# A change to a kernel

A Trainium2 kernel in Tile. Each change is traced through the code before it is run; then its result is given, and at the end why.

## The inputs

From the reference program:

~~~python
D_MODEL = 2048
BATCH = 1
SEQ = 512
DEPTH = 1
CHUNK = 64
Q_BLOCK = 128
N_MIXERS = 3
RMS_EPS = 1e-6
SB_HEADS = 16
SB_HEAD_DIM = D_MODEL // SB_HEADS
HG_HEADS = 16
HG_KEY_DIM = D_MODEL // HG_HEADS
HG_VAL_DIM = D_MODEL // HG_HEADS
HG_WIDTH = HG_HEADS * HG_KEY_DIM
MLA_HEADS = 16
MLA_NOPE = 128
MLA_ROPE = 64
MLA_V = 128
MLA_Q_RANK = 768
MLA_KV_RANK = 512
ROPE_THETA = 10000.0
D_FF = 4 * D_MODEL
kernel_name = "hybrid_stickbreak_hgrn2_mla_stream"
_drawn_inputs = setup_inputs
def setup_inputs(seed: int = 0) -> dict:
    key = jax.random.key(seed)
    ks = jax.random.split(key, 20)
    n_sb, n_hg, n_mla = _n_layers_of(0), _n_layers_of(1), _n_layers_of(2)
    def w(k, shape, fan_in):
        return jax.random.normal(k, shape, jnp.float32) * (fan_in ** -0.5)
    def gain(k, shape):
        return 1.0 + 0.02 * jax.random.normal(k, shape, jnp.float32)
    return {
        "x": jax.random.normal(ks[0], (BATCH, SEQ, D_MODEL), jnp.float32),
        "positions": jnp.broadcast_to(jnp.arange(SEQ, dtype=jnp.int32), (BATCH, SEQ)),
        "norm_mix": gain(ks[1], (DEPTH, D_MODEL)),
        "norm_mlp": gain(ks[2], (DEPTH, D_MODEL)),
        "final_norm": gain(ks[3], (D_MODEL,)),
        "sb_w_qkv": w(ks[4], (n_sb, D_MODEL, 3 * SB_HEADS * SB_HEAD_DIM), D_MODEL),
        "sb_w_o": w(ks[5], (n_sb, SB_HEADS * SB_HEAD_DIM, D_MODEL), SB_HEADS * SB_HEAD_DIM),
        "hg_w_in": w(ks[6], (n_hg, D_MODEL, 3 * HG_WIDTH + HG_HEADS * HG_VAL_DIM), D_MODEL),
        "hg_lb_logits": 0.5 * jax.random.normal(ks[7], (DEPTH, HG_WIDTH), jnp.float32),
        "hg_g_norm": gain(ks[8], (n_hg, HG_VAL_DIM)),
        "hg_w_o": w(ks[9], (n_hg, HG_HEADS * HG_VAL_DIM, D_MODEL), HG_HEADS * HG_VAL_DIM),
        "mla_w_dkv": w(ks[10], (n_mla, D_MODEL, MLA_Q_RANK + MLA_KV_RANK + MLA_ROPE), D_MODEL),
        "mla_q_norm": gain(ks[11], (n_mla, MLA_Q_RANK)),
        "mla_kv_norm": gain(ks[12], (n_mla, MLA_KV_RANK)),
        "mla_w_uq": w(ks[13], (n_mla, MLA_Q_RANK, MLA_HEADS * (MLA_NOPE + MLA_ROPE)), MLA_Q_RANK),
        "mla_w_ukv": w(ks[14], (n_mla, MLA_KV_RANK, MLA_HEADS * (MLA_NOPE + MLA_V)), MLA_KV_RANK),
        "mla_w_o": w(ks[15], (n_mla, MLA_HEADS * MLA_V, D_MODEL), MLA_HEADS * MLA_V),
        "mlp_w1": w(ks[16], (DEPTH, D_MODEL, D_FF), D_MODEL),
        "mlp_w2": w(ks[17], (DEPTH, D_FF, D_MODEL), D_FF),
    }
def setup_inputs(seed=0):
    import zlib
    import numpy as np
    out = dict(_drawn_inputs(seed))
    spreads = {}
    factors = {'norm_mix': 3.896, 'norm_mlp': 3.344, 'final_norm': 2.939}
    for name, (base, spread) in spreads.items():
        noise = np.random.default_rng([zlib.crc32(name.encode()), seed]).standard_normal(out[name].shape)
        drawn = base * np.exp(spread * noise) if base else spread * noise
        out[name] = __import__('jax').numpy.asarray(drawn.astype(out[name].dtype))
    for name, factor in factors.items():
        out[name] = (out[name] * factor).astype(out[name].dtype)
    return out
~~~

## The kernel

This version passes the check below.

~~~python
from contextlib import ExitStack
import concourse.bass as bass
import concourse.tile as tile
from concourse import mybir
from concourse._compat import with_exitstack
from concourse.masks import make_identity
F32 = mybir.dt.float32
F32R = mybir.dt.float32r
AF = mybir.ActivationFunctionType
ALU = mybir.AluOpType
PSUM = bass.MemoryType.PSUM
DRAM = bass.MemoryType.DRAM
P = 128
S = 512
D = 2048
DF = 8192
H = 16
NT = S // P
NK = D // P
W = 512
G = 2
EPS = 1e-6
NWARM = 10
class Panel:
    def __init__(self, srcs, nk, acts, weights_still, evac):
        self.srcs = srcs
        self.nk = nk
        self.acts = acts
        self.weights_still = weights_still
        self.evac = evac
@with_exitstack
def trunk_kernel(
    ctx: ExitStack,
    tc: tile.TileContext,
    x: bass.AP,
    x_t: bass.AP,
    g_mix: bass.AP,
    g_mlp: bass.AP,
    g_fin: bass.AP,
    w_qkv: bass.AP,
    w_o: bass.AP,
    w_1: bass.AP,
    w_2: bass.AP,
    out: bass.AP,
):
    nc = tc.nc
    const = ctx.enter_context(tc.tile_pool(name="const", bufs=1))
    tp = ctx.enter_context(tc.tile_pool(name="tp", bufs=60))
    wp = ctx.enter_context(tc.tile_pool(name="wp", bufs=6))
    rp = ctx.enter_context(tc.tile_pool(name="rp", bufs=2))
    acc_a = ctx.enter_context(tc.tile_pool(name="acc_a", bufs=4, space=PSUM))
    dram = ctx.enter_context(tc.tile_pool(name="dram", bufs=1, space=DRAM))
    h_dram = {(tb, n): dram.tile([P, W], F32, name=f"h_{tb}_{n}") for tb in range(NT) for n in range(4)}
    a_dram = {(name, u, i): dram.tile([P, 2, 256], F32, name=f"a{name}_{u}_{i}")
              for name in ("11", "12", "s1", "s4", "s2", "s3", "22") for u in range(DF // 512) for i in range(2)}
    homes = {"more": tp}
    def slot(dt=F32, name="t", pool=None):
        return (pool or tp).tile([P, W], dt, name=name, tag="t")
    def f(ap):
        return ap.bitcast(F32)
    gm = const.tile([P, NK], F32, name="gm")
    gl = const.tile([P, NK], F32, name="gl")
    nc.gpsimd.dma_start(gm, g_mix)
    ones = const.tile([P, P], F32, name="ones")
    nc.vector.memset(ones, 1.0)
    stat = const.tile([P, 64], F32, name="stat")
    nc.scalar.activation(stat[:, 0:1], ones[:, 0:1], AF.Square)
    ident = const.tile([P, P], F32, name="ident")
    make_identity(nc, ident)
    rstd = const.tile([P, NT], F32, name="rstd")
    qs, nqs = stat[:, 12:16], stat[:, 16:20]
    ss_h, ms_h, rho = stat[:, 20:36], stat[:, 36:40], stat[:, 40:44]
    cond, nrho = stat[:, 4:8], stat[:, 8:12]
    ss_f = stat[:, 44:64]
    fin = const.tile([P, 5 * NT], F32, name="fin")
    tmp = const.tile([P, 12], F32, name="tmp")
    def rsqrt(dst, v, t0, t1):
        nc.scalar.activation(t0, v, AF.Sqrt)
        nc.vector.reciprocal(t0, t0)
        nc.vector.tensor_tensor(out=t1, in0=t0, in1=t0, op=ALU.mult)
        nc.vector.tensor_tensor(out=t1, in0=t1, in1=v, op=ALU.mult)
        nc.vector.tensor_scalar(out=t1, in0=t1, scalar1=-0.5, scalar2=1.5, op0=ALU.mult, op1=ALU.add)
        nc.vector.tensor_tensor(out=dst, in0=t0, in1=t1, op=ALU.mult)
    panels, pieces = [], []
    state = {"dma": 0, "split": 0}
    raws, splits = {}, {}
    def add_panel(p):
        panels.append(p)
        p.first_piece = len(pieces)
        for g in range(p.nk // G):
            pieces.append((p, g))
    def halves(i):
        return [slice(j, j + 1) for j in range(G)] if i == 0 else [slice(0, G)]
    def load(n):
        while state["dma"] < min(n, len(pieces)):
            i = state["dma"]
            p, g = pieces[i]
            raw = rp.tile([P, G, W], F32, name="raw", tag="raw")
            at = 0
            for w, r0, c0, width in p.srcs:
                src = w[r0 + g * G * P : r0 + (g + 1) * G * P, c0 : c0 + width]
                src = src.rearrange("(j p) n -> p j n", p=P)
                for js in halves(i):
                    nc.sync.dma_start(raw[:, js, at : at + width], src[:, js, :])
                at += width
            raws[i] = raw
            state["dma"] += 1
    def split(n):
        while state["split"] < min(n, len(pieces)):
            i = state["split"]
            load(i + 1)
            raw = raws.pop(i)
            hi = wp.tile([P, G, W], F32R, name="whi", tag="w")
            lo = wp.tile([P, G, W], F32R, name="wlo", tag="w")
            for js in halves(i):
                nc.scalar.copy(hi[:, js, :], raw[:, js, :])
                nc.vector.tensor_tensor(
                    out=lo[:, js, :], in0=raw[:, js, :], in1=f(hi[:, js, :]), op=ALU.subtract)
            splits[i] = [(hi[:, j, :], lo[:, j, :]) for j in range(G)]
            state["split"] += 1
    def mm3(ps, a, b, start, stop, goes_on=False):
        nc.tensor.matmul(ps, lhsT=a[0], rhs=b[0], start=start, stop=False, skip_group_check=goes_on)
        nc.tensor.matmul(ps, lhsT=a[0], rhs=b[1], start=False, stop=False, skip_group_check=goes_on)
        nc.tensor.matmul(ps, lhsT=a[1], rhs=b[0], start=False, stop=stop, skip_group_check=goes_on)
    def ahead(i):
        split(i + 1)
        load(i + 4)
        split(i + 3)
    def run(p, pool, step=None, steps=1, behind=None):
        banks = [pool.tile([P, W], F32, name=f"acc{b}", tag="acc") for b in range(4)]
        ng = p.nk // G
        for g in range(ng):
            i = p.first_piece + g
            ahead(i)
            if behind and g == ng - 1:
                behind()
            parts = splits.pop(i)
            for b in range(4):
                if step is not None and b % (4 // steps) == 4 // steps - 1:
                    step()
                for j in range(G):
                    k = g * G + j
                    act = p.acts(k)
                    ca = slice(b * P, (b + 1) * P)
                    hi, lo = parts[j]
                    if p.weights_still:
                        a = (hi[:, ca], lo[:, ca])
                        m = act
                    else:
                        a = (act[0][:, ca], act[1][:, ca])
                        m = (hi, lo)
                    mm3(banks[b], a, m, k == 0, k == p.nk - 1)
                if g == ng - 1:
                    p.evac(b, banks[b])
    xT = {}
    o_in = [{} for _ in range(4)]
    qT, kT, vv = {}, {}, {}
    def evac_v(grp):
        def go(tb, ps):
            hi, lo = slot(F32R, "vhi"), slot(F32R, "vlo")
            nc.scalar.activation(hi, ps, AF.Copy, scale=rstd[:, tb : tb + 1])
            nc.vector.scalar_tensor_tensor(
                out=lo, in0=ps, scalar=rstd[:, tb : tb + 1], in1=f(hi), op0=ALU.mult, op1=ALU.subtract)
            vv[grp, tb] = (hi, lo)
        return go
    own = {}
    units = []
    behind = []
    def evac_qk(pair):
        def go(b, ps):
            h = 2 * pair + b % 2
            if b < 2:
                hi, lo = slot(F32R, "qhi"), slot(F32R, "qlo")
                nc.scalar.copy(hi, ps)
                nc.vector.tensor_tensor(out=lo, in0=ps, in1=f(hi), op=ALU.subtract)
                qT[h] = (hi, lo)
            else:
                t, hi, lo = slot(F32, "kt"), slot(F32R, "khi"), slot(F32R, "klo")
                nc.vector.tensor_tensor(out=t, in0=ps, in1=own["rstd_bc"], op=ALU.mult)
                nc.scalar.copy(hi, t)
                nc.vector.tensor_tensor(out=lo, in0=t, in1=f(hi), op=ALU.subtract)
                kT[h] = (hi, lo)
            if b == 3:
                units.extend((hh, qb) for hh in (2 * pair, 2 * pair + 1) for qb in range(NT))
        return go
    hn = {}
    mixes = {}
    half_in = {}
    mixed = {}
    def evac_o(c, q):
        def go(p, m, ps):
            th, nh, sign, last = SINK[p]
            tb, n = 2 * th + m, 2 * q + nh
            if (tb, n) not in hn:
                hn[tb, n] = slot(F32, "h")
                nc.scalar.copy(hn[tb, n], ps)
            else:
                t = hn[tb, n]
                nc.vector.tensor_tensor(out=t, in0=t, in1=ps, op=ALU.add if sign > 0 else ALU.subtract)
            t = hn[tb, n]
            if not last:
                return
            if c == 0:
                nc.gpsimd.dma_start(t, x[tb * P : (tb + 1) * P, n * W : (n + 1) * W], accum_op=ALU.add)
                return
            nc.sync.dma_start(h_dram[tb, n], t)
            if q == 0:
                square_h(tb, n, t)
            if m:
                if q:
                    half_ready(th, n)
                elif p == 6:
                    condition()
                    for nn in range(2):
                        for h in range(2):
                            half_ready(h, nn)
        return go
    def square_h(tb, n, t):
        junk = slot(F32, "junk")
        nc.scalar.activation(junk, t, AF.Square, accum_out=ss_h[:, tb * 4 + n : tb * 4 + n + 1])
    def square_late(tb, n):
        t = slot(F32, "h", homes["more"])
        nc.sync.dma_start(t, h_dram[tb, n])
        nc.scalar.activation(t, t, AF.Square, accum_out=ss_h[:, tb * 4 + n : tb * 4 + n + 1])
    def half_ready(th, n):
        pairs = (2 * n, 2 * n + 1)
        side.append(lambda: scale_h(th, n))
        for kp in pairs:
            side.append(lambda kp=kp: turn_h(th, kp))
        if th == 0:
            for kp in pairs:
                if kp < 4:
                    mixes[kp] = mix_h(kp)
                side.append(mixes[kp % 4][kp // 4])
        elif n < 2:
            side.extend(mixes[kp][5] for kp in pairs)
        else:
            rest = [[mixes[kp - 4][i] for kp in pairs] for i in (2, 3, 4, 6)]
            if n == 3:
                owed[:] = rest
            else:
                ends = [theirs + mine for mine, theirs in zip(rest, owed)]
                side.extend(t for tasks in ends for t in tasks)
    owed = []
    def scaled_split(ps, g, k):
        hi, lo = slot(F32R, "thi"), slot(F32R, "tlo")
        nc.scalar.activation(hi, ps, AF.Copy, scale=g[:, k : k + 1])
        nc.vector.scalar_tensor_tensor(
            out=lo, in0=ps, scalar=g[:, k : k + 1], in1=f(hi), op0=ALU.mult, op1=ALU.subtract)
        return hi, lo
    def condition():
        v = tmp[:, 0:4]
        by_n = ss_h.rearrange("p (b n) -> p b n", n=4)
        nc.vector.tensor_tensor(out=v, in0=by_n[:, :, 0], in1=by_n[:, :, 1], op=ALU.add)
        nc.vector.tensor_scalar(out=v, in0=v, scalar1=2.0 / D, scalar2=EPS, op0=ALU.mult, op1=ALU.add)
        nc.scalar.activation(v, v, AF.Sqrt)
        nc.vector.reciprocal(cond, v)
    def token_scales():
        sums, t0 = tmp[:, 8:12], tmp[:, 4:8]
        nc.vector.tensor_reduce(
            out=sums, in_=ss_h.rearrange("p (b n) -> p b n", n=4), axis=mybir.AxisListType.X, op=ALU.add)
        nc.vector.tensor_scalar(out=ms_h, in0=sums, scalar1=1.0 / D, scalar2=EPS, op0=ALU.mult, op1=ALU.add)
        nc.vector.tensor_tensor(out=t0, in0=cond, in1=cond, op=ALU.mult)
        nc.vector.tensor_tensor(out=t0, in0=t0, in1=ms_h, op=ALU.mult)
        nc.vector.reciprocal(rho, t0)
        nc.vector.tensor_scalar(out=nrho, in0=rho, scalar1=-1.0, scalar2=None, op0=ALU.mult)
    hs = {}
    def scale_h(th, n):
        for tb in (2 * th, 2 * th + 1):
            hs[tb, n] = slot(F32, "hs")
            if n > 1 and tb % 2:
                nc.vector.tensor_scalar(
                    out=hs[tb, n], in0=hn[tb, n], scalar1=cond[:, tb : tb + 1], scalar2=None, op0=ALU.mult)
            else:
                nc.scalar.activation(hs[tb, n], hn[tb, n], AF.Copy, scale=cond[:, tb : tb + 1])
    def turn_h(th, kp):
        n, jj = kp // 2, kp % 2
        tag = "at" if jj else "ot"
        if th == 0:
            tag = "z"
        ps = att_ps.tile([P, 2, 256], F32, name="ht", tag=tag, bufs=2 if tag == "z" else 1)
        for i in range(2):
            c = slice((2 * jj + i) * P, (2 * jj + i + 1) * P)
            for m in range(2):
                nc.tensor.transpose(out=ps[:, i, m * P : (m + 1) * P], in_=hs[2 * th + m, n][:, c], identity=ident)
        t = slot(F32, "hin").rearrange("p (i q) -> p i q", q=256)
        for i in range(2):
            nc.scalar.activation(t[:, i, :], ps[:, i, :], AF.Copy, scale=gl[:, 2 * kp + i : 2 * kp + i + 1])
        half_in[th, kp] = t
    def operand(name):
        pool = homes["more"] if name in ("22h", "22l") else tp
        return slot(F32R, name, pool).rearrange("p (i q) -> p i q", q=256)
    def mix_tasks(blocks, keep):
        got = {}
        def part(name, a):
            hi, lo = operand(name + "h"), operand(name + "l")
            nc.scalar.copy(hi, a)
            nc.vector.tensor_tensor(out=lo, in0=a, in1=f(hi), op=ALU.subtract)
            keep(name, hi, lo)
        def mix(name, a, b, op, over=None):
            got[name] = over if over is not None else slot(F32, "mix").rearrange("p (i q) -> p i q", q=256)
            nc.vector.tensor_tensor(out=got[name], in0=a, in1=b, op=op)
        def s1():
            mix("s1", blocks(1, 0), blocks(1, 1), ALU.subtract)
            part("s1", got["s1"])
        def s4():
            mix("s2", got["s1"], blocks(0, 0), ALU.subtract, got["s1"])
            mix("s4", blocks(0, 1), got["s2"], ALU.add, blocks(0, 1))
            part("s4", got["s4"])
        def s3():
            mix("s3", blocks(0, 0), blocks(1, 0), ALU.subtract)
            part("s3", got["s3"])
        return [lambda: part("11", blocks(0, 0)), lambda: part("12", blocks(0, 1)), s1, s4,
                lambda: part("s2", got["s2"]), s3, lambda: part("22", blocks(1, 1))]
    def mix_h(jp):
        def keep(name, hi, lo):
            mixed.setdefault(name, {})[jp] = (hi, lo)
        return mix_tasks(lambda th, kh: half_in[th, jp + 4 * kh], keep)
    def mix_a(u, done):
        def keep(name, *parts):
            for i, t in enumerate(parts):
                nc.sync.dma_start(a_dram[name, u, i], f(t))
        return mix_tasks(lambda th, kh: done[th, kh], keep)
    def mix_o(g):
        def keep(name, hi, lo):
            mixed.setdefault(name, {})["o", g] = (hi, lo)
        return mix_tasks(lambda th, kh: o_in[g][th, kh], keep)
    def load_a(c, names):
        for name in names:
            for pl in range(2):
                parts = (operand(name + "h"), operand(name + "l"))
                for i, t in enumerate(parts):
                    nc.sync.dma_start(f(t), a_dram[name, 2 * c + pl, i])
                mixed[name][c, pl] = parts
    ORDER = (
        ("11", "a", "x", (0, 1)),
        ("12", "c", "z", None),
        ("s1", "a", "y", "b"),
        ("s4", "b", "y", (0, 1)),
        ("s2", "a", "x", "c"),
        ("s3", "b", "x", None),
        ("22", "a", "x", None),
    )
    FIRST = {"a": (0, 0), "b": (1, 1), "c": (1, 0)}
    class Unit:
        def __init__(self, block, jn, width, evac):
            self.block, self.jn, self.width, self.evac = block, jn, width, evac
            self.raw, self.acc = {}, {}
        def fetch(self, chain):
            for pc in range(2):
                pool, tag = {"a": (homes["r"], "ra"), "b": (homes["r"], "rb"), "c": (rp, "raw")}[chain]
                t = pool.tile([P, self.jn, self.width], F32, name=tag, tag=tag,
                              bufs={"a": 4, "b": 2, "c": 2}[chain])
                nc.sync.dma_start(t, self.block(*FIRST[chain], pc))
                self.raw[chain, pc] = t
    units2 = []
    order = []
    ready = {}
    done = {"split": 0, "run": 0}
    def split2(upto):
        while done["split"] < min(upto, len(order)):
            i = done["split"]
            n, p = order[i]
            u, (_, chain, _, more) = units2[n], ORDER[p]
            parts = []
            for pc in range(2):
                raw = u.raw[chain, pc]
                hi = wp.tile([P, u.jn, u.width], F32R, name="whi", tag="w")
                lo = wp.tile([P, u.jn, u.width], F32R, name="wlo", tag="w")
                nc.scalar.copy(hi, raw)
                nc.vector.tensor_tensor(out=lo, in0=raw, in1=f(hi), op=ALU.subtract)
                parts.append((hi, lo))
                if more == "c" and n <= NO:
                    nc.gpsimd.dma_start(raw, u.block(*FIRST["c"], pc), accum_op=ALU.add)
                elif more == "b" and n == NO:
                    nc.gpsimd.dma_start(raw, u.block(*FIRST["b"], pc), accum_op=ALU.add)
                elif more in ("b", "c"):
                    nc.vector.tensor_tensor(out=raw, in0=raw, in1=u.raw[more, pc], op=ALU.add)
                elif more:
                    nc.gpsimd.dma_start(raw, u.block(*more, pc), accum_op=ALU.add)
            ready[i] = parts
            done["split"] += 1
            for number, chain, ahead_by in ((1 if n == NO else 4, "c", 1), (5, "b", 1), (6, "a", 2)):
                if p == number and n + ahead_by < len(units2):
                    units2[n + ahead_by].fetch(chain)
    side = []
    def run2(count, pools, pace=1, step=None):
        for _ in range(count):
            i = done["run"]
            done["run"] += 1
            un, p = order[i]
            u, still = units2[un], NO <= un < END1
            n = 256 if still else W
            left, _, name, _ = ORDER[p]
            split2(i + 2)
            parts = ready.pop(i)
            fresh = (name, 0) not in u.acc
            for s in range(2):
                if fresh:
                    u.acc[name, s] = pools[name].tile([P, W], F32, name="acc2", tag="acc")
                ps = u.acc[name, s][:, 0:n]
                cs = slice(s * P, (s + 1) * P)
                for j in range(2 * u.jn):
                    hi, lo = (t[:, j % u.jn, :] for t in parts[j // u.jn])
                    ah, al = (t[:, j % 2, :] for t in mixed[left][u.key(j)])
                    start, stop = fresh and j == 0, j == 2 * u.jn - 1
                    if still:
                        mm3(ps, (hi[:, cs], lo[:, cs]), (ah, al), start, stop, True)
                    else:
                        mm3(ps, (ah[:, cs], al[:, cs]), (hi, lo), start, stop, True)
                u.evac(p, s, ps)
                if step:
                    step()
                for _ in range(pace):
                    if side:
                        go = side.pop(0)
                        if go:
                            go()
            if (un, p) in afterwards:
                afterwards[un, p]()
    afterwards = {}
    def evac_1(u):
        got, done = {}, {}
        tasks = mix_a(u, done)
        def tile_of(name):
            if name not in got:
                pool = homes["more"] if name == "y1" else tp
                got[name] = slot(F32, name, pool).rearrange("p (i q) -> p i q", q=256)
            return got[name]
        def store(t, th, kh):
            nc.scalar.activation(t, t, AF.Square)
            done[th, kh] = t
            if (th, kh) == (1, 0):
                side.extend([tasks[2], None, tasks[3], None, None, tasks[4], None, tasks[5], None])
            else:
                side.append(tasks[{(0, 0): 0, (0, 1): 1, (1, 1): 6}[th, kh]])
        def go(p, s, ps):
            if p == 0:
                nc.scalar.copy(tile_of("p1")[:, s, :], ps)
            elif p == 1:
                c = tile_of("p1")
                nc.vector.tensor_tensor(out=c[:, s, :], in0=ps, in1=c[:, s, :], op=ALU.add)
                if s:
                    nc.scalar.activation(c, c, AF.Relu)
                    store(c, 0, 0)
            elif p == 2:
                nc.scalar.copy(tile_of("y1")[:, s, :], ps)
            elif p == 3:
                got["y", s] = ps
            elif p == 4:
                c = tile_of("u2")
                nc.scalar.copy(c[:, s, :], ps)
                nc.vector.tensor_tensor(out=c[:, s, :], in0=got["y", s], in1=c[:, s, :], op=ALU.subtract)
                if s:
                    nc.scalar.activation(c, c, AF.Relu)
                    store(c, 0, 1)
            elif p == 5:
                c = tile_of("y1")
                nc.vector.tensor_tensor(out=c[:, s, :], in0=c[:, s, :], in1=ps, op=ALU.subtract)
                if s:
                    nc.scalar.activation(c, c, AF.Relu)
                    store(c, 1, 1)
            elif p == 6:
                c = tile_of("c21")
                nc.scalar.activation(c[:, s, :], ps, AF.Relu)
                if s:
                    store(c, 1, 0)
        return go
    SINK = ((0, 0, 1, False), (0, 0, 1, True), (1, 1, 1, False), (0, 1, 1, False), (0, 1, -1, True), (1, 1, -1, True),
            (1, 0, 1, True))
    def evac_2(c, q):
        def go(p, m, ps):
            th, nh, sign, last = SINK[p]
            tb, n = 2 * th + m, 2 * q + nh
            t = hn[tb, n]
            by = (rho if sign > 0 else nrho)[:, tb : tb + 1]
            nc.vector.scalar_tensor_tensor(out=t, in0=ps, scalar=by, in1=t, op0=ALU.mult, op1=ALU.add)
            if last and c == NC2 - 1:
                final(tb, n)
        return go
    def final(tb, n):
        t = hn[tb, n]
        ends = 3 if tb < 2 else 2
        at = tb * 5 + (4 if n == ends else n)
        junk = slot(F32, "junk")
        nc.scalar.activation(junk, t, AF.Square, accum_out=ss_f[:, at : at + 1])
        if n != ends:
            nc.gpsimd.tensor_tensor(out=t, in0=t, in1=g_bc[n], op=ALU.mult)
        if n == 5 - ends:
            base = fin[:, tb : tb + 1]
            nc.vector.tensor_reduce(
                out=base, in_=ss_f[:, tb * 5 : tb * 5 + 4], axis=mybir.AxisListType.X, op=ALU.add)
            nc.vector.tensor_scalar(out=base, in0=base, scalar1=1.0 / D, scalar2=EPS, op0=ALU.mult, op1=ALU.add)
        if n == ends:
            finish(tb)
    g_bc = {}
    def load_h(ns):
        for n in ns:
            for tb in range(NT):
                hn[tb, n] = slot(F32, "h")
                nc.sync.dma_start(hn[tb, n], h_dram[tb, n])
    def load_gain():
        for n in range(4):
            g_bc[n] = slot(F32, "gain")
            nc.scalar.dma_start(g_bc[n], g_fin[:, n * W : (n + 1) * W].broadcast_to([P, W]))
            nc.gpsimd.tensor_scalar(out=g_bc[n], in0=g_bc[n], scalar1=-0.5, scalar2=None, op0=ALU.mult)
        nc.vector.memset(ss_f, 0.0)
    def first_weights():
        units2[0].fetch("c")
        split2(1)
    def finish(tb):
        ends = 3 if tb < 2 else 2
        base, v, t0, t1, r = (fin[:, 4 * i + tb : 4 * i + tb + 1] for i in range(5))
        last = ss_f[:, tb * 5 + 4 : tb * 5 + 5]
        nc.scalar.activation(t0, last, AF.Sqrt, scale=1.0 / D, bias=base)
        nc.vector.tensor_scalar(out=v, in0=last, scalar1=1.0 / D, scalar2=base, op0=ALU.mult, op1=ALU.add)
        nc.vector.reciprocal(t0, t0)
        nc.vector.scalar_tensor_tensor(out=t1, in0=t0, scalar=v, in1=t0, op0=ALU.mult, op1=ALU.mult)
        nc.vector.scalar_tensor_tensor(out=r, in0=t1, scalar=-3.0, in1=t0, op0=ALU.add, op1=ALU.mult)
        for n in (ends, 0, 5 - ends, 1):
            y = hn[tb, n]
            if n == ends:
                nc.vector.scalar_tensor_tensor(out=y, in0=y, scalar=r, in1=g_bc[n], op0=ALU.mult, op1=ALU.mult)
            elif n < 2:
                nc.scalar.activation(y, y, AF.Copy, scale=r)
            else:
                nc.vector.tensor_scalar(out=y, in0=y, scalar1=r, scalar2=None, op0=ALU.mult)
            queue = nc.scalar if n < 2 else nc.sync
            queue.dma_start(out[tb * P : (tb + 1) * P, n * W : (n + 1) * W], y)
    x_acts = xT.__getitem__
    qkv_panels = []
    for grp in range(4):
        p = Panel([(w_qkv, 0, 2 * D + grp * W, W)], NK, x_acts, False, evac_v(grp))
        add_panel(p)
        qkv_panels.append(p)
        for pair in (2 * grp, 2 * grp + 1):
            p = Panel([(w_qkv, 0, pair * 256, 256), (w_qkv, 0, D + pair * 256, 256)], NK, x_acts, True, evac_qk(pair))
            add_panel(p)
            qkv_panels.append(p)
    N1 = DF // 512
    NC2 = DF // 1024
    def unit_1(u):
        def block(kh, nh, pc):
            r, c = kh * 1024 + pc * 512, u * 512 + nh * 256
            return w_1[r : r + 512, c : c + 256].rearrange("(j p) n -> p j n", p=P)
        x = Unit(block, 4, 256, evac_1(u))
        x.key = lambda j: j // 2
        return x
    def unit_2(w, c, q, evac, key):
        def block(kh, nh, pc):
            r, cc = 512 * (2 * c + pc) + 256 * kh, 1024 * q + 512 * nh
            return w[r : r + 256, cc : cc + 512].rearrange("(j p) n -> p j n", p=P)
        x = Unit(block, 2, W, evac(c, q))
        x.key = lambda j: key(c, j // 2)
        return x
    NO = 4
    END1 = NO + N1
    units2.extend(unit_2(w_o, c, q, evac_o, lambda c, j: ("o", 2 * c + j)) for c in range(2) for q in range(2))
    units2.extend(unit_1(u) for u in range(N1))
    units2.extend(unit_2(w_2, c, q, evac_2, lambda c, j: (c, j)) for c in range(NC2) for q in range(2))
    order.append((0, 0))
    for un in range(len(units2)):
        if un == NO:
            order.extend([(NO + 1, 0), (NO, 1), (NO + 1, 1)])
        order.extend((un, p) for p in range(1, 5) if (un, p) not in order)
        if un + 1 < len(units2) and un != NO:
            order.append((un + 1, 0))
        order.extend((un, p) for p in range(5, 7))
    attention = ExitStack()
    apool = attention.enter_context(tc.tile_pool(name="ap", bufs=2, side="right"))
    own["first"] = apool.tile([P, S], F32, name="first", tag="first", bufs=1)
    nc.gpsimd.memset(own["first"], 0.0)
    nc.gpsimd.tensor_copy(own["first"][:, 0:P], ident)
    own["rstd_bc"] = apool.tile([P, S], F32, name="rstd_bc", tag="rstd_bc", bufs=1)
    with tc.tile_pool(name="att_ps", bufs=1, space=PSUM) as att_ps:
        with tc.tile_pool(name="xp", bufs=3) as xp:
            sq = xp.tile([P, G, S], F32, name="sq", tag="sq", bufs=1)
            warm = att_ps.tile([P, W], F32, name="warm", tag="z", bufs=2)
            for _ in range(NWARM):
                nc.tensor.matmul(warm[:, 0:P], lhsT=ones, rhs=ones, start=True, stop=True)
            def square(c, xc):
                if c == 0:
                    nc.scalar.activation(sq, xc, AF.Square)
                else:
                    x2 = xp.tile([P, G, S], F32, name="x2", tag="x2", bufs=1)
                    nc.scalar.activation(x2, xc, AF.Square)
                    nc.vector.tensor_tensor(out=sq, in0=sq, in1=x2, op=ALU.add)
            for c in range(NK // G):
                xc = xp.tile([P, G, S], F32, name="xc", tag="xc")
                rows = x_t[c * G * P : (c + 1) * G * P, :].rearrange("(j p) t -> p j t", p=P)
                if c == 0:
                    for j in range(G):
                        nc.sync.dma_start(xc[:, j, :], rows[:, j, :])
                        if j == 0:
                            load(1)
                else:
                    nc.sync.dma_start(xc, rows)
                for j in range(G):
                    xT[c * G + j] = scaled_split(xc[:, j, :], gm, c * G + j)
                if c < 2:
                    split(c + 1)
                square(c, xc)
            nc.vector.tensor_tensor(out=sq[:, 0, :], in0=sq[:, 0, :], in1=sq[:, 1, :], op=ALU.add)
            def stats():
                ps = att_ps.tile([P, W], F32, name="bc", tag="z", bufs=2)
                nc.tensor.matmul(ps, lhsT=ones, rhs=sq[:, 0, :], start=True, stop=True)
                v, t0, t1 = (xp.tile([P, S], F32, name=n, tag="xq") for n in ("v", "t0", "t1"))
                nc.vector.tensor_scalar(out=v, in0=ps, scalar1=1.0 / D, scalar2=EPS, op0=ALU.mult, op1=ALU.add)
                rstd_bc = own["rstd_bc"]
                rsqrt(rstd_bc, v, t0, t1)
                for tb in range(NT):
                    c = slice(tb * P, (tb + 1) * P)
                    nc.vector.tensor_tensor(out=t0[:, c], in0=rstd_bc[:, c], in1=ident, op=ALU.mult)
                nc.vector.tensor_reduce(
                    out=rstd, in_=t0.rearrange("p (b q) -> p b q", q=P), axis=mybir.AxisListType.X, op=ALU.add)
                nc.vector.tensor_scalar(out=qs, in0=rstd, scalar1=float(P) ** -0.5, scalar2=None, op0=ALU.mult)
                nc.vector.tensor_scalar(out=nqs, in0=qs, scalar1=-1.0, scalar2=None, op0=ALU.mult)
            later = [None] * 4 + [stats]
            def once():
                if later:
                    go = later.pop(0)
                    if go:
                        go()
            nc.sync.dma_start(gl, g_mlp)
            run(qkv_panels[0], acc_a, once)
        homes["r"] = ctx.enter_context(tc.tile_pool(name="ra", bufs=4))
        with attention:
            at_hi, at_lo = {}, {}
            def scores(u):
                h, qb = u
                n = S - qb * P
                q, k = qT[h], kT[h]
                z = att_ps.tile([P, W], F32, name="z", tag="z", bufs=2)
                qc, kc = slice(qb * P, (qb + 1) * P), slice(qb * P, S)
                mm3(z[:, 0:n], (q[0][:, qc], q[1][:, qc]), (k[0][:, kc], k[1][:, kc]), True, True)
                rest = apool.tile([P, S + 1], F32, name="rest", tag="rest")
                beta = apool.tile([P, S], F32, name="beta", tag="beta")
                nc.gpsimd.memset(rest[:, 0:1], 0.0)
                nc.scalar.activation(rest[:, 1 : n + 1], z[:, 0:n], AF.Sigmoid, scale=nqs[:, qb : qb + 1])
                nc.scalar.activation(beta[:, 0:n], z[:, 0:n], AF.Sigmoid, scale=qs[:, qb : qb + 1])
                nc.vector.tensor_tensor_scan(
                    out=rest[:, 1 : n + 1], data0=rest[:, 1 : n + 1], data1=own["first"][:, 0:n],
                    initial=0.0, op0=ALU.mult, op1=ALU.max)
                nc.vector.tensor_tensor(out=beta[:, 0:n], in0=beta[:, 0:n], in1=rest[:, 0:n], op=ALU.mult)
                return u, beta
            def turn(u, beta):
                h, qb = u
                n = S - qb * P
                ps = att_ps.tile([P, W], F32, name="at", tag="at")
                for kb in range(NT - qb):
                    nc.tensor.transpose(
                        out=ps[:, kb * P : (kb + 1) * P], in_=beta[:, kb * P : (kb + 1) * P], identity=ident)
                if qb == 0:
                    at_hi[h] = apool.tile([P, 13, P], F32R, name="athi", tag="athi", bufs=1)
                    at_lo[h] = apool.tile([P, 13, P], F32R, name="atlo", tag="atlo", bufs=1)
                d = slice(4 * qb, 3 * qb + 4)
                nc.scalar.copy(at_hi[h][:, d, :], ps[:, 0:n].rearrange("p (b q) -> p b q", q=P))
                nc.vector.tensor_tensor(
                    out=at_lo[h][:, d, :], in0=ps[:, 0:n].rearrange("p (b q) -> p b q", q=P),
                    in1=f(at_hi[h][:, d, :]), op=ALU.subtract)
                if qb == NT - 1:
                    weighed.append(h)
            def values(h):
                ps = att_ps.tile([P, W], F32, name="ot", tag="ot")
                hc = slice((h % 4) * P, (h % 4 + 1) * P)
                for kb in range(NT - 1, -1, -1):
                    v = vv[h // 4, kb]
                    blocks = slice(kb, 4 * kb + 1, 3)
                    mm3(ps[:, 0 : (kb + 1) * P], (v[0][:, hc], v[1][:, hc]),
                        (at_hi[h][:, blocks, :], at_lo[h][:, blocks, :]), kb == NT - 1, kb == 0)
                g, kh, i = h // 4, h % 4 // 2, h % 2
                for th in range(2):
                    if i == 0:
                        o_in[g][th, kh] = slot(F32, "oin").rearrange("p (i q) -> p i q", q=256)
                    nc.scalar.copy(o_in[g][th, kh][:, i, :], ps[:, th * 256 : (th + 1) * 256])
                if h % 4 == 3:
                    tasks = mix_o(g)
                    if g % 2 == 0:
                        owed_o[:] = tasks
                    else:
                        side.extend(t for both in zip(owed_o, tasks) for t in both)
            weighed, owed_o = [], []
            def step():
                if weighed:
                    values(weighed.pop(0))
                if len(behind) == 2 or (behind and not units):
                    turn(*behind.pop(0))
                if units:
                    behind.append(scores(units.pop(0)))
            for p in qkv_panels[1:-1]:
                run(p, acc_a, step, 2)
            units2[0].fetch("a")
            units2[0].fetch("b")
            units2[1].fetch("a")
            def step_on():
                step()
                if side:
                    side.pop(0)()
            run(qkv_panels[-1], acc_a, step_on, 2, behind=first_weights)
            one = {"x": acc_a, "y": acc_a, "z": acc_a}
            run2(8, one, 0, step)
            while units or behind or weighed:
                step()
        homes["more"] = ctx.enter_context(tc.tile_pool(name="more", bufs=12, side="right"))
        run2(order.index((NO - 1, 1)) - done["run"], one, 1)
        run2(1, one, 2)
        run2(order.index((NO + 1, 0)) + 1 - done["run"], one, 3)
    with tc.tile_pool(name="acc_b", bufs=4, space=PSUM) as acc_b:
        pools = {"x": acc_a, "y": acc_b, "z": acc_b}
        def begin(names, ns):
            def go():
                load_h(ns)
                load_a(0, names)
            return go
        last = END1 - 1
        for p, names, ns in ((0, ("11",), ()), (1, ("12",), (0,)), (2, ("s1",), (1,)), (3, ("s4", "s2"), ()),
                             (4, ("s3", "22"), ()), (5, (), (2,)), (6, (), (3,))):
            afterwards[last, p] = begin(names, ns)
        for c in range(1, NC2):
            def queue_loads(c=c):
                for name, *_ in ORDER:
                    side.extend([lambda name=name: load_a(c, (name,)), None])
            afterwards[END1 + 2 * (c - 1), 5] = queue_loads
        afterwards[END1 + 2 * NC2 - 3, 5] = load_gain
        for i in range(2 * NT):
            afterwards[NO + 4 + i, 1] = lambda i=i: square_late(i // 2, 2 + i % 2)
        afterwards[NO + 4 + 2 * NT, 1] = token_scales
        run2(6, pools, pace=2)
        run2(len(order) - done["run"], pools)
def kernel(x, norm_mix, norm_mlp, final_norm, sb_w_qkv, sb_w_o, mlp_w1, mlp_w2, **unused):
    import numpy as np
    import concourse.bacc as bacc
    from concourse.bass_utils import run_bass_kernel_spmd
    def columns(g):
        return np.ascontiguousarray(np.asarray(g).reshape(NK, P).T)
    arrays = {
        "x": np.ascontiguousarray(np.asarray(x)[0, ::-1, :]),
        "x_t": np.ascontiguousarray(np.asarray(x)[0, ::-1, :].T),
        "g_mix": columns(norm_mix),
        "g_mlp": columns(norm_mlp),
        "g_fin": np.ascontiguousarray(np.asarray(final_norm).reshape(1, D)),
        "w_qkv": np.ascontiguousarray(np.asarray(sb_w_qkv)[0]),
        "w_o": np.ascontiguousarray(np.asarray(sb_w_o)[0]),
        "w_1": np.ascontiguousarray(np.asarray(mlp_w1)[0]),
        "w_2": np.ascontiguousarray(np.asarray(mlp_w2)[0]),
    }
    nc = bacc.Bacc("TRN2", target_bir_lowering=False, num_devices=1)
    args = [
        nc.dram_tensor(name + "_dram", a.shape, mybir.dt.from_np(a.dtype), kind="ExternalInput").ap()
        for name, a in arrays.items()
    ]
    y = nc.dram_tensor("y_dram", (S, D), F32, kind="ExternalOutput").ap()
    with tile.TileContext(nc) as tc:
        trunk_kernel(tc, *args, y)
    r = run_bass_kernel_spmd(nc, [{name + "_dram": a for name, a in arrays.items()}], core_ids=[0])
    got = r.results[0]["y_dram"]
    return np.ascontiguousarray(got[::-1, :])[None]
~~~

## The check

Each version is built for the chip and then run in the instruction-level simulator with its race detector on. The run must end, and the outputs must be finite and agree with the reference within bounds. A version can fail by a data race, a semaphore race, a deadlock, NaN or inf, wrong values, a read of memory that it has not written, or a refusal by the build. The simulator fills memory that was never written with NaN and refuses most reads of bytes that still belong to an earlier tile. Tile gives a tile its slot at its first write; tiles of one tag take their slots in the order in which the code first writes them, while other ready work may be reordered; a deadlock over slots is found when the kernel is built. The race detector takes semaphore waits and drains, with what follows from them, as order. Queue order serves between TensorE's matmuls and transposes, except in the row-tile case below; on another engine it does not order a compute instruction's write after an earlier compute instruction's read, whatever the distance. It also counts as data races, when nothing orders them, two engines on one PSUM bank and 32-partition quadrant, reads included; two matmuls from different row tiles of one tiling mode into one bank and quadrant; and two Pool instructions in which different Q7 cores both read or both write the same 16 partitions, the cores being counted from each operand's start partition. A wait on an engine's compute instruction covers its earlier compute instructions. Most reads of SBUF or PSUM bytes last written under another tensor's name are refused, padding included.

## Change 1, to the kernel above

~~~diff
--- before.py
+++ after.py
@@ -20,7 +20,7 @@
 W = 512
 G = 2
 EPS = 1e-6
-NWARM = 10
+NWARM = 14
 class Panel:
     def __init__(self, srcs, nk, acts, weights_still, evac):
         self.srcs = srcs
@@ -45,8 +45,8 @@
 ):
     nc = tc.nc
     const = ctx.enter_context(tc.tile_pool(name="const", bufs=1))
-    tp = ctx.enter_context(tc.tile_pool(name="tp", bufs=60))
-    wp = ctx.enter_context(tc.tile_pool(name="wp", bufs=6))
+    tp = ctx.enter_context(tc.tile_pool(name="tp", bufs=57))
+    wp = ctx.enter_context(tc.tile_pool(name="wp", bufs=8))
     rp = ctx.enter_context(tc.tile_pool(name="rp", bufs=2))
     acc_a = ctx.enter_context(tc.tile_pool(name="acc_a", bufs=4, space=PSUM))
     dram = ctx.enter_context(tc.tile_pool(name="dram", bufs=1, space=DRAM))
@@ -60,7 +60,7 @@
         return ap.bitcast(F32)
     gm = const.tile([P, NK], F32, name="gm")
     gl = const.tile([P, NK], F32, name="gl")
-    nc.gpsimd.dma_start(gm, g_mix)
+    nc.scalar.dma_start(gm, g_mix)
     ones = const.tile([P, P], F32, name="ones")
     nc.vector.memset(ones, 1.0)
     stat = const.tile([P, 64], F32, name="stat")
@@ -113,7 +113,10 @@
             hi = wp.tile([P, G, W], F32R, name="whi", tag="w")
             lo = wp.tile([P, G, W], F32R, name="wlo", tag="w")
             for js in halves(i):
-                nc.scalar.copy(hi[:, js, :], raw[:, js, :])
+                if i:
+                    nc.scalar.copy(hi[:, js, :], raw[:, js, :])
+                else:
+                    nc.vector.tensor_copy(out=hi[:, js, :], in_=raw[:, js, :])
                 nc.vector.tensor_tensor(
                     out=lo[:, js, :], in0=raw[:, js, :], in1=f(hi[:, js, :]), op=ALU.subtract)
             splits[i] = [(hi[:, j, :], lo[:, j, :]) for j in range(G)]
@@ -384,6 +387,23 @@
                 if p == number and n + ahead_by < len(units2):
                     units2[n + ahead_by].fetch(chain)
     side = []
+    def multiply(u, still, left, parts, s, ps, fresh):
+        cs = slice(s * P, (s + 1) * P)
+        for j in range(2 * u.jn):
+            hi, lo = (t[:, j % u.jn, :] for t in parts[j // u.jn])
+            ah, al = (t[:, j % 2, :] for t in mixed[left][u.key(j)])
+            start, stop = fresh and j == 0, j == 2 * u.jn - 1
+            if still:
+                mm3(ps, (hi[:, cs], lo[:, cs]), (ah, al), start, stop, True)
+            else:
+                mm3(ps, (ah[:, cs], al[:, cs]), (hi, lo), start, stop, True)
+    def last_two(u, *parts):
+        for s in range(2):
+            for p in (5, 6):
+                left, _, name, _ = ORDER[p]
+                ps = u.acc[name, s]
+                multiply(u, False, left, parts[p - 5], s, ps, False)
+                u.evac(p, s, ps)
     def run2(count, pools, pace=1, step=None):
         for _ in range(count):
             i = done["run"]
@@ -394,20 +414,16 @@
             left, _, name, _ = ORDER[p]
             split2(i + 2)
             parts = ready.pop(i)
+            if un == len(units2) - 1 and p == 5:
+                last_two(u, parts, ready.pop(i + 1))
+                done["run"] += 1
+                return
             fresh = (name, 0) not in u.acc
             for s in range(2):
                 if fresh:
                     u.acc[name, s] = pools[name].tile([P, W], F32, name="acc2", tag="acc")
                 ps = u.acc[name, s][:, 0:n]
-                cs = slice(s * P, (s + 1) * P)
-                for j in range(2 * u.jn):
-                    hi, lo = (t[:, j % u.jn, :] for t in parts[j // u.jn])
-                    ah, al = (t[:, j % 2, :] for t in mixed[left][u.key(j)])
-                    start, stop = fresh and j == 0, j == 2 * u.jn - 1
-                    if still:
-                        mm3(ps, (hi[:, cs], lo[:, cs]), (ah, al), start, stop, True)
-                    else:
-                        mm3(ps, (ah[:, cs], al[:, cs]), (hi, lo), start, stop, True)
+                multiply(u, still, left, parts, s, ps, fresh)
                 u.evac(p, s, ps)
                 if step:
                     step()
@@ -494,11 +510,10 @@
         if n == ends:
             finish(tb)
     g_bc = {}
-    def load_h(ns):
-        for n in ns:
-            for tb in range(NT):
-                hn[tb, n] = slot(F32, "h")
-                nc.sync.dma_start(hn[tb, n], h_dram[tb, n])
+    def load_h(th, n):
+        for tb in (2 * th, 2 * th + 1):
+            hn[tb, n] = slot(F32, "h")
+            nc.sync.dma_start(hn[tb, n], h_dram[tb, n])
     def load_gain():
         for n in range(4):
             g_bc[n] = slot(F32, "gain")
@@ -707,20 +722,24 @@
         run2(order.index((NO + 1, 0)) + 1 - done["run"], one, 3)
     with tc.tile_pool(name="acc_b", bufs=4, space=PSUM) as acc_b:
         pools = {"x": acc_a, "y": acc_b, "z": acc_b}
-        def begin(names, ns):
+        def begin(names, halves):
             def go():
-                load_h(ns)
                 load_a(0, names)
+                for half in halves:
+                    load_h(*half)
             return go
         last = END1 - 1
-        for p, names, ns in ((0, ("11",), ()), (1, ("12",), (0,)), (2, ("s1",), (1,)), (3, ("s4", "s2"), ()),
-                             (4, ("s3", "22"), ()), (5, (), (2,)), (6, (), (3,))):
-            afterwards[last, p] = begin(names, ns)
+        for un, p, names, halves in (
+                (last, 0, ("11",), ()), (last, 1, ("12",), ((0, 0),)), (last, 2, ("s1",), ((1, 1),)),
+                (last, 3, ("s4",), ()), (last, 4, (), ((0, 1),)), (last, 5, ("s2",), ()),
+                (last, 6, ("s3",), ((0, 2),)), (END1, 1, ("22",), ((1, 0),)), (END1, 2, (), ((1, 3),)),
+                (END1, 4, (), ((0, 3),)), (END1, 5, (), ((1, 2),))):
+            afterwards[un, p] = begin(names, halves)
         for c in range(1, NC2):
             def queue_loads(c=c):
                 for name, *_ in ORDER:
                     side.extend([lambda name=name: load_a(c, (name,)), None])
-            afterwards[END1 + 2 * (c - 1), 5] = queue_loads
+            afterwards[END1 + 2 * (c - 1), 6] = queue_loads
         afterwards[END1 + 2 * NC2 - 3, 5] = load_gain
         for i in range(2 * NT):
             afterwards[NO + 4 + i, 1] = lambda i=i: square_late(i // 2, 2 + i % 2)
~~~

### Trace

1. The diff, in order.
- `NWARM` 10→14: more matmuls into `warm` (att_ps tag z).
- `tp` 60→57 slots of tag t (2 KiB each); `wp` 6→8 slots of tag w (4 KiB each).
- `gm` load moves from the gpsimd queue to the scalar queue.
- `split`: piece 0's `hi` is made by VectorE.
- `multiply` is factored out; `last_two` interleaves passes 5 and 6 of the last unit by s.
- `load_h(th, n)` loads two h tiles; the `begin` table is spread over END1-1 and END1, with `load_a` first.
- `queue_loads` hangs on pass 6 instead of 5.

2. Warm-up. Each matmul has start=True and stop=True over the same 128 columns of one tile, reading `ones`, which is memset beforehand. TensorE order covers writes from one row tile, and nobody reads `warm`. Four more change nothing.

3. Space, in bytes per partition. const with 32-byte rounding: 64+64+512+256+512+32+96+64=1600. tp 57·2048=116736. wp 8·4096=32768. rp 8192. Base: 159296. The ap pool: first and rstd_bc 4096, rest 2·2080=4160, beta 4096, athi and atlo 13312; together 25664. xp: sq 4096, x2 4096, xc 12288, xq 6144; together 26624. Sum 211584. The Trainium skill's SBUF page gives 224−16, about 208 KiB, or about 212,800, so about 1,200 bytes remain. Later, ra and rb (24576) replace xp, and `more` (24576) replaces ap. Both sums are smaller. It fits.

4. `gm` by the scalar queue: an fp32 copy of a [128,16] tile is legal there, and Tile tracks the write before `scaled_split` reads it. The `tensor_copy` to F32R for piece 0 has SBUF on both sides, and `lo` subtracts that same rounded `hi`. Sound.

5. Does 57 still hold what tag t must keep alive? `xT` is 16 k × (thi, tlo) = 32 tiles, read until the last panel, qk7. Each v panel makes 4×2=8 tiles. Each qk panel makes 8 lasting tiles (q and k, hi and lo, two heads) and a transient `kt` per k bank. Each finished group leaves 4 `oin` tiles. The panel order is v0 qk0 qk1 v1 qk2 qk3 v2 qk4 qk5 v3 qk6 qk7.

6. When do `oin` tiles die? Their readers are the `mix_o` tasks. `values(7)` puts those of groups 0 and 1 into `side`. `run(p, acc_a, step, 2)` serves panels 1 to 10, and `step` never pops `side`; only `step_on` does, in the last panel. Groups 0, 1 and 2 therefore all persist through qk6.

7. First trips. After v0: 40. qk0 evacuation peaks at 40+4+2+3=49. Each panel has 16 steps; 8 units need 11 steps (scores at 1 to 8, the last turn at 10, `values` at 11), so a pair finishes inside the next panel. qk1: 32+8+2 before evacuation, peak 51. v1: 32+4+8=44. qk2 peaks at 53. qk3: 32+4+8+2=46, peak 55. v2 ends at 32+8+8=48. qk4 peaks at 48+9=57, exactly full.

8. Middle trip, qk5. Heads 8 and 9 are done, leaving 32 xT + 8 oin + 8 vv[2] + 2 oin = 50. Bank 0 makes 52, bank 1 makes 54, bank 2 peaks at 57 and leaves 56. Bank 3's `kt` makes 57, and `khi` of head 11 wants a 58th. Is that fatal? Head 10 already has q and k, and its four scores write only z, rest and beta, while its turns write `at` and athi/atlo. None needs tag t. This ready work may be scheduled ahead, after which head 10's four q/k slots are released. The stall resolves, so exceeding the count in code order is not by itself a deadlock.

9. v3. Heads 10 and 11 finish, `oin` reaches 12 tiles and vv[2] dies; vv[3] adds 8. Live: 32+12+8=52.

10. qk6 evacuation, heads 12 and 13. Bank 0: qhi, qlo of head 12, 54. Bank 1: those of head 13, 56. Bank 2: `t, hi, lo = slot(F32, "kt"), slot(F32R, "khi"), slot(F32R, "klo")`; the write of `kt` takes 57. `nc.scalar.copy(hi, t)` needs slot 58 of 57.

11. What could free a slot?
- `kt` of head 12 is read by this copy and by the subtraction after it, so it stays.
- q of heads 12 and 13 is read by scores that need k of those heads, not yet written.
- vv[3] is read by `values(12)` to `values(15)`, which need those scores.
- `oin` tiles are read by mix tasks. `part` and `mix("s1", ...)` first write new tag-t tiles later in code order than this `khi`, so they cannot overtake it.
- `xT` is last read by qk7 in all four accumulator banks. `acc_a` has 4 slots. The fourth holds qk6's bank 3, read only by head 13's `kt` write, itself a tag-t first write behind `khi` and `klo` of head 12. Hence qk7's bank 3 never starts, and no xT tile reaches its last reader.
Every one of the 57 holders waits, directly or through another, on the blocked copy.

12. Cross-check against 60 slots: bank 2 peaks at 59, leaving 58; bank 3's kt makes 59, khi 60, and klo asks for a 61st. By then head 12 is complete, its scores run ahead as in step 8, and four slots return. So the passing version survives by that route, and 57 cuts one bank too early for it. The disagreement of 61 with 60 is thereby resolved.

13. Remaining places, briefly. `last_two`: `split2(i + 2)` makes ready[i+1] before it is popped. The bank order x for s=0, then s=1, keeps pass 5 and pass 6 on the accumulators ORDER names: both are "x", where both passes share `u.acc["x", s]` with start False.

14. That sharing needs care: could pass 6 add onto pass 5's sum wrongly? The original also accumulates both into the x chain, and `evac_2` reads after pass 5 and after pass 6 for the same s; the interleaving preserves that sequence per s. `final` for a row block still sees n=3 for tb 2 and 3 from pass 5 before n=2 from pass 6. Values stay the same.

15. `load_h` pairs: END1's pass 0 and pass 1 sink to (0,0), loaded at (last,1). Pass 2 needs (1,1), passes 3 and 4 need (0,1), and pass 6 needs (1,0), loaded after (END1,1). Unit END1+1 needs (0,2), (1,3), (0,3) and (1,2) in turn, each loaded earlier. `load_a` of "22" after (END1,1) precedes its pass 6. `queue_loads` one pass later still places loads in the following unit. These close.

16. Forecast: the riskiest item is the pool cut. The qk6 evacuation at bank 2 asks for a 58th slot, with all 57 holders depending on it. This is independent of timing and is found while the schedule is built, before any value exists. Deadlock is expected first.

Verdict before the run: it deadlocks (chance of passing: 8 in 100).

### Result

The version deadlocked.

~~~text
DeadlockException: Deadlock detected!
Tile rb_5332 (needed by I-5333, InstDMACopy from kernel.py::357) is waiting for a slot of tag 'rb' (without tag= or offset=, a tile's tag is its name) of pool 'ra' (bufs=2); all of that tag's slots are held by rb_4460, rb_4462.
Tile ra_5389 (needed by I-5390, InstDMACopy from kernel.py::357) is waiting for a slot of tag 'ra' (without tag= or offset=, a tile's tag is its name) of pool 'ra' (bufs=4); all of that tag's slots are held by ra_4456, ra_4458, ra_4464, ra_4466.
Tile rest_4559 (needed by I-4561, InstMemset from kernel.py::653) is waiting for a slot of tag 'rest' (without tag= or offset=, a tile's tag is its name) of pool 'ap' (bufs=2); all of that tag's slots are held by rest_4489, rest_4516.
Tile khi_4439 (needed by I-4442, InstTensorCopy from kernel.py::183) is waiting for a slot of tag 't' of pool 'tp' (bufs=57); all of that tag's slots are held by kt_4438, oin_1249, oin_1251, oin_1682, oin_1684, oin_2389, oin_2391, oin_2822, oin_2824, oin_3529, oin_3531, oin_3962, oin_3964, qhi_4418, qhi_4428, qlo_4419, qlo_4429, thi_362, thi_366, thi_379, thi_383, thi_398, thi_402, thi_411, thi_415, thi_424, thi_428, thi_437, thi_441, thi_450, thi_454, thi_463, thi_467, tlo_363, tlo_367, tlo_380, tlo_384, tlo_399, tlo_403, tlo_412, tlo_416, tlo_425, tlo_429, tlo_438, tlo_442, tlo_451, tlo_455, [cut]
Tile whi_4612 (needed by I-4614, InstTensorCopy from kernel.py::117) is waiting for a slot of tag 'w' of pool 'wp' (bufs=8); all of that tag's slots are held by whi_4377, whi_4408, whi_4475, whi_4536, wlo_4378, wlo_4409, wlo_4476, wlo_4537.
Tile raw_4683 (needed by I-4684, InstDMACopy from kernel.py::104) is waiting for a slot of tag 'raw' (without tag= or offset=, a tile's tag is its name) of pool 'rp' (bufs=2); all of that tag's slots are held by raw_4533, raw_4609.
[cut]
~~~

## Trying a fix

Steps 10 and 11 found this: `khi_4439` is head 12's `khi`, refused at `bufs=57` while `kt_4438` and `qhi_4428`, `qlo_4429` of head 13 hold slots. A repair must complete head 12 before head 13's q. `wp` must stay 8, since `last_two` holds eight w tiles.

~~~diff
--- before.py
+++ after.py
@@ -139,5 +139,5 @@
                 behind()
             parts = splits.pop(i)
-            for b in range(4):
+            for b in (0, 2, 1, 3) if p.weights_still else range(4):
                 if step is not None and b % (4 // steps) == 4 // steps - 1:
                     step()
~~~

Banks 0 and 2 now finish head 12: 52 live tiles, two for q, then kt, khi and klo make exactly 57. Its scores can run and return four slots, so head 13 also ends at 57. No space is added and `evac_qk` still queues its units at bank 3. The margin is zero at this point; later counts for `side` tasks and the output projection stay near 55. The tail with `last_two` and `load_h` has not yet been run, which is the main remaining risk. Chance of passing: 77 in 100.

The patched version passed the check.

The run confirms that evacuating bank 2 before bank 1 ends the deadlock at 57 slots; it was not run on a chip. This cures the fault: head 12's `kt`, `khi` and `klo` now fit. It gives up the even spacing of `step`, now called before the third and fourth banks. "A repair must complete head 12" and "must stay 8" are too strong: more room for tag `t`, if the space for it were found beyond the roughly 1,200 bytes of step 3, or another home for the eight tiles, would serve. "Stay near 55" is false in code order: qk7 starts at 60, and the first `side` task makes 62.

## Why change 1 failed

The rule comes from the check's text: tiles of one tag are first written in code order, while other ready work may run ahead. A request over the limit is therefore fatal only if no holder's last reader can run without the waiting write itself or a later first write of that tag.

Before the change, 60 slots protected these lines: head 12's hi and lo fit at 59, so its q and k were complete and its scores could return four slots before head 13 needed them.

On a chip. The build stops while the instructions are being ordered, so no program exists and nothing reaches a chip.

The trace in hindsight. The forecast of a deadlock was right, and steps 10 and 11 decided it; both hold. Step 8's doubt, whether qk5's 58th request is already fatal, is settled: the build got past it with 57 slots, as that step argued. Step 12's count of 61 against 60 agrees with the first kernel, which passes at 60. The failing build never ran the `load_h` and `load_a` timing of step 15; the patched version keeps those lines and passes.

To carry over. When a change shrinks a shared tag's `bufs`, count the live tiles panel by panel. At each request over the limit, ask whether some holder's last reader can run without the waiting write itself or a later first write of that tag.
